# A change to a kernel

A Trainium2 kernel in Tile. Each change is traced through the code before it is run; then its result is given, and at the end why.

## The inputs

From the reference program:

~~~python
D_MODEL = 2048
BATCH = 1
SEQ = 2048
DEPTH = 1
D_MIX = D_MODEL
W_POOL = D_MIX // 2
W_LRU = D_MIX - W_POOL
POOL_WINDOWS = (2, 4, 8, 16)
N_POOL_GROUPS = len(POOL_WINDOWS)
POOL_GROUP = W_POOL // N_POOL_GROUPS
N_LRU_HEADS = 4
LRU_HEAD = W_LRU // N_LRU_HEADS
N_DIR = 2
CONV_WIDTH = 4
LRU_C = 8.0
EPS = 1e-6
kernel_name = "bidir_hybrid_pool_rglru_block"
_first_inputs = setup_inputs
_narrow_inputs = setup_inputs
~~~

The reference program's inputs, by name, type and shape:

~~~text
x: float32 [1, 2048, 2048]
c: float32 [1, 2048]
norm_g: float32 [1, 2048]
w_ada: float32 [1, 2048, 6144]
b_ada: float32 [1, 6144]
w_in: float32 [1, 2048, 4096]
b_in: float32 [1, 4096]
w_pool: float32 [1, 4, 256, 256]
b_pool: float32 [1, 4, 256]
pool_scale: float32 [1, 1024]
conv_w: float32 [1, 4, 1024]
conv_b: float32 [1, 1024]
w_gate: float32 [1, 2, 4, 256, 512]
b_gate: float32 [1, 2, 4, 512]
lru_lambda: float32 [1, 2, 1024]
out_norm_pool_g: float32 [1, 1024]
out_norm_lru_g: float32 [1, 1024]
w_out: float32 [1, 2048, 2048]
b_out: float32 [1, 2048]
final_norm_g: float32 [2048]
~~~

## The kernel

This version passes the check below.

~~~python
from collections import defaultdict
from contextlib import ExitStack
import concourse.bass as bass
import concourse.tile as tile
from concourse import mybir
from concourse._compat import with_exitstack
F32 = mybir.dt.float32
F32R = mybir.dt.float32r
AF = mybir.ActivationFunctionType
ALU = mybir.AluOpType
D = 2048
S = 2048
EPS = 1e-6
TB = 512
PAD = 8
WINDOWS = (2, 4, 8, 16)
GROUPS = [("L", 0), ("P", 3), ("L", 1), ("L", 2), ("P", 2), ("L", 3), ("P", 1), ("P", 0)]
PAIRS = [1, 4, 6, 7, 0, 2, 3, 5]
_sizes = [("norm_g", 16), ("b_ada", 48), ("b_in", 32), ("b_pool", 8), ("pool_scale", 8), ("conv_w", 32),
          ("conv_b", 8), ("b_gate", 32), ("lam", 16), ("gn_pool", 8), ("gn_lru", 8)]
VO = {}
_o = 0
for _n, _m in _sizes:
    VO[_n] = _o
    _o += _m
NV = _o
EO = {}
_o = 128
for _w in WINDOWS:
    EO[_w] = _o
    _o += _w - 1
NC = _o
@with_exitstack
def layer(ctx: ExitStack, tc: tile.TileContext, xc, xn, c, wada, win, wgate, wpool, wout, vecs, consts, bout, fng, out):
    nc = tc.nc
    pool = lambda name, bufs, **kw: ctx.enter_context(tc.tile_pool(name=name, bufs=bufs, **kw))
    one = pool("one", 1)
    s_p = pool("s", 8)
    m_p = pool("m", 3)
    raw_p = pool("raw", 7)
    big_p = pool("big", 8)
    tmp_p = pool("tmp", 10)
    gw_p = pool("gw", 1)
    uch_p = pool("uch", 1)
    dram = pool("dram", 1, space=bass.MemoryType.DRAM)
    ps_m = pool("ps_m", 5, space=bass.MemoryType.PSUM)
    ps_x = pool("ps_x", 3, space=bass.MemoryType.PSUM)
    def raw(name):
        return raw_p.tile([128, 2, TB], F32, tag="raw", name=name)
    def tmp(name):
        return tmp_p.tile([128, TB + 16], F32, tag="tmp", name=name)
    def big(name):
        return big_p.tile([128, S + 2 * PAD], F32, tag="big", name=name)
    def pm():
        return ps_m.tile([128, TB], F32, tag="pm", name="pm")
    def px():
        return ps_x.tile([128, TB], F32, tag="px", name="px")
    load = nc.sync.dma_start
    store = nc.sync.dma_start
    act = nc.scalar.activation
    vtt = nc.vector.tensor_tensor
    stt = nc.vector.scalar_tensor_tensor
    ptt = nc.gpsimd.tensor_tensor
    vec = one.tile([128, NV], F32, name="vec")
    cst = one.tile([128, NC], F32, name="cst")
    ones = one.tile([128, 128], F32, name="ones")
    epsc = one.tile([128, 1], F32, name="epsc")
    mod = one.tile([128, 48], F32, name="mod")
    sc = one.tile([128, 16], F32, name="sc")
    shv = one.tile([128, 16], F32, name="shv")
    gcol = one.tile([128, 16], F32, name="gcol")
    bias = one.tile([128, 8, 4], F32, name="bias")
    sp8 = one.tile([128, 16], F32, name="sp8")
    sp4 = one.tile([128, 16], F32, name="sp4")
    pbias = one.tile([128, 8], F32, name="pbias")
    carry = one.tile([128, 2, 2], F32, name="carry")
    ssq = one.tile([128, 16, 4], F32, name="ssq")
    rst = one.tile([128, 16], F32, name="rst")
    def V(name, i, n=1):
        return vec[:, VO[name] + i:VO[name] + i + n]
    gscr = [[dram.tile([128, 2, TB], F32, name=f"gs{g}_{t}") for t in range(4)] for g in range(8)]
    hscr = [[dram.tile([128, 2, TB], F32, name=f"hs{g}_{t}") for t in range(4)] for g in range(4)]
    yscr = [[dram.tile([128, 2, TB], F32, name=f"ys{g}_{t}") for t in range(4)] for g in range(8)]
    rscr = [dram.tile([128, TB], F32, name=f"rs{t}") for t in range(4)]
    bg = defaultdict(list)
    def at(t, fn, *a):
        bg[t].append((fn, a))
    NT1 = 256
    NT = 384
    def where1(t):
        g, i = divmod(t, 32)
        if g == 0 and i < 16:
            return 0, i % 2, i // 2
        return g, i // 8, i % 8
    def where2(t):
        i = t - NT1
        return i // 32, i // 8 % 4, i % 8
    S_t = {}
    M_t = {}
    xraw = {}
    wraw = {}
    yraw = {}
    xacc = {}
    def m_load(t):
        if t >= NT:
            return
        r = raw("xr")
        if t < NT1:
            g, tb, p = where1(t)
            load(out=r, in_=xc[tb, p])
        else:
            tb, dc, p = where2(t)
            load(out=r, in_=wout[p, dc])
        xraw[t] = r
    def m_split(t):
        if t >= NT:
            return
        r = xraw.pop(t)
        m = m_p.tile([128, 2, 2, TB], F32R, tag="m", name="m")
        mf = m.bitcast(F32)
        act(out=m[:, 0], in_=r, func=AF.Copy)
        vtt(out=m[:, 1], in0=r, in1=mf[:, 0], op=ALU.subtract)
        M_t[t] = m
        if t < 32:
            g, tb, p = where1(t)
            if tb % 2 == 0 and p == 0:
                xacc["t"] = big("xacc")
            a = xacc["t"][:, tb % 2 * 1024:tb % 2 * 1024 + 1024].rearrange("p (j t) -> p j t", j=2)
            if p == 0:
                act(out=a, in_=r, func=AF.Square)
            else:
                act(out=r, in_=r, func=AF.Square)
                ptt(out=a, in0=a, in1=r, op=ALU.add)
            if p == 7:
                ptt(out=a[:, 0], in0=a[:, 0], in1=a[:, 1], op=ALU.add)
                xacc[tb] = a[:, 0]
    def w_load(g, p):
        r = raw("wr")
        load(out=r, in_=win[g, p])
        wraw[g, p] = r
    cacc = {}
    def c_acc(g, p, r):
        if p == 0:
            cacc[g] = tmp("cacc")
        a = cacc[g][:, :TB]
        for j in range(2):
            k = 2 * p + j
            if k == 0:
                nc.vector.tensor_scalar(out=a, in0=r[:, j], scalar1=shv[:, 0:1], scalar2=None, op0=ALU.mult)
            else:
                stt(out=a, in0=r[:, j], scalar=shv[:, k:k + 1], in1=a, op0=ALU.mult, op1=ALU.add)
    def c_fin(g):
        a = cacc.pop(g)
        ps = px()
        for n in range(4):
            nc.tensor.matmul(out=ps[:, n:n + 1], lhsT=a[:, n * 128:(n + 1) * 128], rhs=ones[:, 0:1], start=True, stop=True)
        vtt(out=bias[:, g], in0=ps[:, 0:4], in1=V("b_in", 4 * g, 4), op=ALU.add)
    def w_split(g, p, with_c):
        r = wraw.pop((g, p))
        s = s_p.tile([128, 2, 2, TB], F32R, tag="s", name="s")
        sf = s.bitcast(F32)
        for j in range(2):
            k = 2 * p + j
            act(out=s[:, 0, j], in_=r[:, j], func=AF.Copy, scale=sc[:, k:k + 1])
            stt(out=s[:, 1, j], in0=r[:, j], scalar=sc[:, k:k + 1], in1=sf[:, 0, j], op0=ALU.mult, op1=ALU.subtract)
        if with_c:
            c_acc(g, p, r)
        S_t[g, p] = s
    def y_load(tb, p):
        r = raw("yr")
        load(out=r, in_=yscr[PAIRS[p]][tb])
        yraw[tb, p] = r
    def y_split(tb, p):
        r = yraw.pop((tb, p))
        s = s_p.tile([128, 2, 2, TB], F32R, tag="s", name="s")
        sf = s.bitcast(F32)
        rn = sq[GROUPS[PAIRS[p]][0]][:, tb * TB:(tb + 1) * TB]
        for j in range(2):
            vtt(out=r[:, j], in0=r[:, j], in1=rn, op=ALU.mult)
        act(out=s[:, 0], in_=r, func=AF.Copy)
        vtt(out=s[:, 1], in0=r, in1=sf[:, 0], op=ALU.subtract)
        S_t[8 + tb, p] = s
    def mm3(ps, a, asl, b, j, first, last, jb=None):
        nc.tensor.matmul(out=ps, lhsT=a[:, 0, j, asl], rhs=b[:, 0, j], start=first, stop=False)
        nc.tensor.matmul(out=ps, lhsT=a[:, 0, j, asl], rhs=b[:, 1, j], start=False, stop=False)
        nc.tensor.matmul(out=ps, lhsT=a[:, 1, j, asl], rhs=b[:, 0, j], start=False, stop=last)
    ada_t = {}
    cact = {}
    def make_cact():
        t = big("cact")[:, :D]
        load(out=t, in_=c.broadcast_to([128, D]))
        cact["t"] = t
    def cact_silu():
        act(out=cact["t"], in_=cact["t"], func=AF.Silu)
    def ada_load(i):
        t = big("ada")[:, :D]
        load(out=t, in_=wada[i])
        ada_t[i] = t
    def ada_dot(i):
        t = ada_t.pop(i)
        nc.vector.tensor_tensor_reduce(out=t, in0=t, in1=cact["t"], op0=ALU.mult, op1=ALU.add, scale=1.0, scalar=0.0,
                                       accum_out=mod[:, i:i + 1])
    def scale_fin(p):
        sl = slice(2 * p, 2 * p + 2)
        v = sc[:, sl]
        vtt(out=v, in0=mod[:, 16 + 2 * p:18 + 2 * p], in1=V("b_ada", 16 + 2 * p, 2), op=ALU.add)
        stt(out=v, in0=v, scalar=1.0, in1=V("norm_g", 2 * p, 2), op0=ALU.add, op1=ALU.mult)
    def shift_fin(i):
        vtt(out=shv[:, i:i + 1], in0=mod[:, i:i + 1], in1=V("b_ada", i), op=ALU.add)
    def rms_chain(src, n, dst):
        ps = px()
        nc.tensor.matmul(out=ps, lhsT=ones, rhs=src, start=True, stop=True)
        act(out=dst, in_=ps, func=AF.Sqrt, scale=1.0 / n, bias=epsc)
        nc.vector.reciprocal(out=dst, in_=dst)
    R_t = {}
    def x_rms(tb):
        r = tmp("rx")
        rms_chain(xacc.pop(tb), D, r[:, :TB])
        store(out=rscr[tb], in_=r[:, :TB])
        R_t[tb] = r
    def r_load(tb):
        r = tmp("rl")
        load(out=r[:, :TB], in_=rscr[tb])
        R_t[tb] = r
    u_t = {}
    g_t = {}
    sq = {}
    def u_alloc(g):
        u_t[g] = []
        for i in range(2):
            u = big(f"u{i}")
            nc.gpsimd.memset(u[:, 0:PAD], 0.0)
            nc.gpsimd.memset(u[:, PAD + S:], 0.0)
            u_t[g].append(u)
    def usl(tb):
        return slice(PAD + tb * TB, PAD + (tb + 1) * TB)
    def evac_raw(g, tb, banks):
        if g not in u_t:
            u_alloc(g)
        gr = raw("gr")
        for n, ps in enumerate(banks):
            dst = u_t[g][n][:, usl(tb)] if n < 2 else gr[:, n - 2]
            if n % 2 == 0:
                act(out=dst, in_=ps, func=AF.Copy)
            else:
                nc.vector.tensor_copy(dst, ps)
        g_t[g, tb] = gr
    def evac_fix(g, tb):
        r = R_t.pop(tb)[:, :TB]
        gr = g_t.pop((g, tb))
        for n in range(4):
            dst = u_t[g][n][:, usl(tb)] if n < 2 else gr[:, n - 2]
            ptt(out=dst, in0=dst, in1=r, op=ALU.mult)
        store(out=gscr[g][tb], in_=gr)
    def evac(g, tb, banks):
        if g not in u_t:
            u_alloc(g)
        r = R_t.pop(tb)[:, :TB]
        gr = raw("gr")
        for n, ps in enumerate(banks):
            dst = u_t[g][n][:, usl(tb)] if n < 2 else gr[:, n - 2]
            vtt(out=dst, in0=ps, in1=r, op=ALU.mult)
        store(out=gscr[g][tb], in_=gr)
    def add_bias(g, tb):
        for i in range(2):
            v = u_t[g][i][:, usl(tb)]
            act(out=v, in_=v, func=AF.Identity, bias=bias[:, g, i:i + 1])
    gw = {}
    gwr = {}
    def gw_load(h, d):
        gwr["r"] = raw("gwr")
        load(out=gwr["r"], in_=wgate[h, d])
    def gw_split():
        r = gwr.pop("r")
        w = gw_p.tile([128, 2, 2, TB], F32R, tag="gw", name="gw")
        act(out=w[:, 0], in_=r, func=AF.Copy)
        vtt(out=w[:, 1], in0=r, in1=w.bitcast(F32)[:, 0], op=ALU.subtract)
        gw["t"] = w
    def sq_alloc(kind):
        t = big("sq" + kind)[:, :S]
        nc.gpsimd.memset(t, 0.0)
        sq[kind] = t
    def lru_unit(g, h, d, tb, b, last):
        U = u_t[g]
        us = slice(PAD - 2 + tb * TB, PAD - 2 + (tb + 1) * TB)
        st = {}
        def conv():
            for i in range(2):
                q = 2 * h + i
                a = tmp("cv")[:, :TB]
                for k in range(4):
                    src = U[i][:, PAD - 2 + k + tb * TB:PAD - 2 + k + (tb + 1) * TB]
                    cw = V("conv_w", 8 * k + q)
                    if k == 0:
                        nc.vector.tensor_scalar(out=a, in0=src, scalar1=cw, scalar2=V("conv_b", q), op0=ALU.mult, op1=ALU.add)
                    else:
                        stt(out=a if k < 3 else U[i][:, us], in0=src, scalar=cw, in1=a, op0=ALU.mult, op1=ALU.add)
        def split():
            st["x"] = x = uch_p.tile([128, 2, 2, TB], F32R, tag="uch", name="uch")
            for i in range(2):
                act(out=x[:, 0, i], in_=U[i][:, us], func=AF.Copy)
                vtt(out=x[:, 1, i], in0=U[i][:, us], in1=x.bitcast(F32)[:, 0, i], op=ALU.subtract)
        def gates(i):
            for w in range(2):
                ps = px()
                m = 2 * w + i
                for j in range(2):
                    mm3(ps, gw["t"], slice(m * 128, (m + 1) * 128), st["x"], j, j == 0, j == 1)
                st["ps", w, i] = ps
        def sig(i):
            for w in range(2):
                v = tmp("ri"[w] + "g")[:, :TB]
                act(out=v, in_=st.pop(("ps", w, i)), func=AF.Sigmoid, bias=V("b_gate", (d * 4 + h) * 4 + 2 * w + i))
                st["ri"[w], i] = v
            ptt(out=st["i", i], in0=st["i", i], in1=U[i][:, us], op=ALU.mult)
        def expo():
            for i in range(2):
                q = d * 8 + 2 * h + i
                t = tmp("th")[:, :TB]
                act(out=t, in_=st["r", i], func=AF.Tanh, scale=sp4[:, q:q + 1])
                st["t", i] = t
            for i in range(2):
                q = d * 8 + 2 * h + i
                act(out=st["r", i], in_=st["r", i], func=AF.Exp, scale=sp8[:, q:q + 1])
        def scan():
            for i in range(2):
                act(out=st["t", i], in_=st["t", i], func=AF.Sqrt)
            if d == 0:
                st["h"] = raw("hf")
            for i in range(2):
                a, t, bx = st["r", i], st["t", i], st["i", i]
                stt(out=t, in0=a, scalar=1.0, in1=t, op0=ALU.add, op1=ALU.mult)
                vtt(out=bx, in0=bx, in1=t, op=ALU.mult)
                first = tb == (0 if d == 0 else 3)
                init = 0.0 if first else carry[:, d, i:i + 1]
                if d == 0:
                    o = st["h"][:, i]
                    nc.vector.tensor_tensor_scan(out=o, data0=a, data1=bx, initial=init, op0=ALU.mult, op1=ALU.add)
                    end = o[:, TB - 1:TB]
                else:
                    o = t
                    nc.vector.tensor_tensor_scan(out=o[:, ::-1], data0=a[:, ::-1], data1=bx[:, ::-1], initial=init,
                                                 op0=ALU.mult, op1=ALU.add)
                    end = o[:, 0:1]
                if tb != (3 if d == 0 else 0):
                    nc.vector.tensor_copy(carry[:, d, i:i + 1], end)
            if d == 0:
                store(out=hscr[h][tb], in_=st["h"])
        def reload():
            st["hf"] = raw("hl")
            load(out=st["hf"], in_=hscr[h][tb])
            st["g"] = raw("gl")
            load(out=st["g"], in_=gscr[g][tb])
        def merge():
            hf, gr = st["hf"], st["g"]
            for i in range(2):
                ptt(out=hf[:, i], in0=hf[:, i], in1=st["t", i], op=ALU.add)
                act(out=gr[:, i], in_=gr[:, i], func=AF.Silu, bias=bias[:, g, 2 + i:3 + i])
            for i in range(2):
                stt(out=gr[:, i], in0=hf[:, i], scalar=V("gn_lru", 2 * h + i), in1=gr[:, i], op0=ALU.mult, op1=ALU.mult)
                act(out=hf[:, i], in_=hf[:, i], func=AF.Square)
                v = sq["L"][:, tb * TB:(tb + 1) * TB]
                ptt(out=v, in0=v, in1=hf[:, i], op=ALU.add)
            store(out=yscr[g][tb], in_=gr)
            if last:
                del u_t[g]
        if d == 0:
            at(b, conv)
        at(b, split)
        at(b + 1, gates, 0)
        at(b + 2, sig, 0)
        at(b + 2, gates, 1)
        at(b + 3, sig, 1)
        at(b + 3, expo)
        at(b + 4, scan)
        if d == 1:
            at(b + 3, reload)
            at(b + 5, merge)
    def pool_unit(g, q, tb, b, last):
        w = WINDOWS[q]
        lo = w // 2
        hi = w - lo - 1
        st = {}
        def sums():
            if tb == 0:
                r = raw("pwr")
                load(out=r[:, :, :256], in_=wpool[q])
                pw = raw_p.tile([128, 2, 2, 256], F32R, tag="raw", name="pw")
                act(out=pw[:, 0], in_=r[:, :, :256], func=AF.Copy)
                vtt(out=pw[:, 1], in0=r[:, :, :256], in1=pw.bitcast(F32)[:, 0], op=ALU.subtract)
                gw["p"] = pw
            U = u_t[g]
            st["x"] = x = uch_p.tile([128, 2, 2, TB], F32R, tag="uch", name="uch")
            for i in range(2):
                t = tmp("pt")
                n = TB + w - 2
                o = PAD + tb * TB - lo
                eng = vtt
                eng(out=t[:, :n], in0=U[i][:, o:o + n], in1=U[i][:, o + 1:o + 1 + n], op=ALU.add)
                k = 2
                while k < w:
                    n -= k
                    eng(out=t[:, :n], in0=t[:, :n], in1=t[:, k:k + n], op=ALU.add)
                    k *= 2
                t = t[:, :TB]
                if tb == 0:
                    vtt(out=t[:, :lo], in0=t[:, :lo], in1=cst[:, EO[w]:EO[w] + lo], op=ALU.mult)
                if tb == 3 and hi:
                    vtt(out=t[:, TB - hi:], in0=t[:, TB - hi:], in1=cst[:, EO[w] + lo:EO[w] + lo + hi], op=ALU.mult)
                stt(out=t, in0=t, scalar=1.0 / w, in1=U[i][:, usl(tb)], op0=ALU.mult, op1=ALU.subtract)
                act(out=x[:, 0, i], in_=t, func=AF.Copy)
                vtt(out=x[:, 1, i], in0=t, in1=x.bitcast(F32)[:, 0, i], op=ALU.subtract)
            if last:
                del u_t[g]
        def mix():
            for m in range(2):
                ps = px()
                for j in range(2):
                    mm3(ps, gw["p"], slice(m * 128, (m + 1) * 128), st["x"], j, j == 0, j == 1)
                st["ps", m] = ps
            st["g"] = raw("gl")
            load(out=st["g"], in_=gscr[g][tb])
        def fin():
            gr = st["g"]
            for m in range(2):
                c_ = 2 * q + m
                y = tmp("py")[:, :TB]
                act(out=y, in_=st.pop(("ps", m)), func=AF.Identity, scale=V("pool_scale", c_), bias=pbias[:, c_:c_ + 1])
                st["y", m] = y
            for m in range(2):
                act(out=gr[:, m], in_=gr[:, m], func=AF.Silu, bias=bias[:, g, 2 + m:3 + m])
            for m in range(2):
                y = st["y", m]
                stt(out=gr[:, m], in0=y, scalar=V("gn_pool", 2 * q + m), in1=gr[:, m], op0=ALU.mult, op1=ALU.mult)
                act(out=y, in_=y, func=AF.Square)
                v = sq["P"][:, tb * TB:(tb + 1) * TB]
                ptt(out=v, in0=v, in1=y, op=ALU.add)
            store(out=yscr[g][tb], in_=gr)
        at(b, sums)
        at(b + 1, mix)
        at(b + 2, fin)
    def softplus():
        t = tmp("sp")
        lam = V("lam", 0, 16)
        e, s, s2, q = (t[:, 16 * i:16 * i + 16] for i in range(4))
        act(out=e, in_=lam, func=AF.Abs)
        act(out=e, in_=e, func=AF.Exp, scale=-1.0)
        nc.vector.tensor_scalar(out=s, in0=e, scalar1=2.0, scalar2=None, op0=ALU.add)
        nc.vector.reciprocal(out=s, in_=s)
        vtt(out=s, in0=s, in1=e, op=ALU.mult)
        vtt(out=s2, in0=s, in1=s, op=ALU.mult)
        nc.vector.tensor_scalar(out=q, in0=s2, scalar1=2.0 / 17, scalar2=2.0 / 15, op0=ALU.mult, op1=ALU.add)
        for k in (13, 11, 9, 7, 5, 3, 1):
            vtt(out=q, in0=q, in1=s2, op=ALU.mult)
            nc.vector.tensor_scalar(out=q, in0=q, scalar1=2.0 / k, scalar2=None, op0=ALU.add)
        vtt(out=q, in0=q, in1=s, op=ALU.mult)
        nc.vector.tensor_scalar(out=e, in0=lam, scalar1=-1.0, scalar2=0.0, op0=ALU.mult, op1=ALU.max)
        vtt(out=q, in0=q, in1=e, op=ALU.add)
        nc.vector.tensor_scalar(out=sp8, in0=q, scalar1=-8.0, scalar2=None, op0=ALU.mult)
        nc.vector.tensor_scalar(out=sp4, in0=q, scalar1=4.0, scalar2=None, op0=ALU.mult)
        vtt(out=pbias, in0=V("b_pool", 0, 8), in1=V("pool_scale", 0, 8), op=ALU.mult)
    o_t = {}
    fin = {}
    def o_load(tb, t):
        o = big("o")[:, :D]
        load(out=o, in_=xn[(4 * tb + t) * 128:(4 * tb + t + 1) * 128])
        o_t[tb, t] = o
    def o_add(tb, t):
        o = o_t[tb, t]
        ptt(out=o, in0=o, in1=fin["gb"], op=ALU.add)
    def rows_load():
        fin["gb"] = gw_p.tile([128, D], F32, tag="gw", name="gb")
        load(out=fin["gb"], in_=bout.broadcast_to([128, D]))
        fin["fg"] = uch_p.tile([128, D], F32, tag="uch", name="fg")
        load(out=fin["fg"], in_=fng.broadcast_to([128, D]))
    def gate_rows(i):
        if i == 0:
            fin["gate"] = big("gate")[:, :D]
        t = tmp("dg")
        for j in range(4):
            k = 4 * i + j
            nc.vector.tensor_scalar(out=t[:, j * 128:(j + 1) * 128], in0=cst[:, 0:128], scalar1=gcol[:, k:k + 1], scalar2=None,
                                    op0=ALU.mult)
        ps = px()
        nc.tensor.matmul(out=ps, lhsT=ones, rhs=t[:, :TB], start=True, stop=True)
        nc.vector.tensor_copy(fin["gate"][:, i * TB:(i + 1) * TB], ps)
        if i == 3:
            ptt(out=fin["gb"], in0=fin["gb"], in1=fin["gate"], op=ALU.mult)
    def out_evac(tb, dc, banks):
        ds = slice(dc * TB, (dc + 1) * TB)
        for t, ps in enumerate(banks):
            v = tmp("ov")[:, :TB]
            o = o_t[tb, t]
            vtt(out=v, in0=ps, in1=fin["gate"][:, ds], op=ALU.mult)
            vtt(out=o[:, ds], in0=o[:, ds], in1=v, op=ALU.add)
            act(out=v, in_=o[:, ds], func=AF.Square, accum_out=ssq[:, 4 * tb + t, dc:dc + 1])
    def out_row(tb, t):
        i = 4 * tb + t
        o = o_t.pop((tb, t))
        s = ssq[:, i]
        r = rst[:, i:i + 1]
        vtt(out=s[:, 0:2], in0=s[:, 0:2], in1=s[:, 2:4], op=ALU.add)
        vtt(out=r, in0=s[:, 0:1], in1=s[:, 1:2], op=ALU.add)
        act(out=r, in_=r, func=AF.Sqrt, scale=1.0 / D, bias=epsc)
        nc.vector.reciprocal(out=r, in_=r)
        stt(out=o, in0=o, scalar=r, in1=fin["fg"], op0=ALU.mult, op1=ALU.mult)
        store(out=out[i * 128:(i + 1) * 128], in_=o)
    LA = 5
    for i in range(16):
        at(12 + i, ada_load, i)
        at(16 + i, ada_dot, i)
        at(16 + i, shift_fin, i)
    at(20, softplus)
    at(15, x_rms, 0)
    at(16, evac_fix, 0, 0)
    at(16, x_rms, 1)
    at(17, evac_fix, 0, 1)
    at(22, x_rms, 2)
    at(30, x_rms, 3)
    def c_again(g, p):
        c_acc(g, p, wraw.pop((g, p)))
    for g, b in ((0, 33), (1, 42)):
        for p in range(8):
            at(b + p - 3, w_load, g, p)
            at(b + p, c_again, g, p)
        at(b + 8, c_fin, g)
    for tb in range(4):
        at(42, add_bias, 0, tb)
        at(max(52, 32 + 8 * tb + 8), add_bias, 1, tb)
    for g in range(2, 8):
        at(32 * g, c_fin, g)
        for tb in range(4):
            at(32 * g + 8 * tb + 8, add_bias, g, tb)
    for g in range(1, 8):
        for tb in range(4):
            at(32 * g + 8 * tb + 4, r_load, tb)
    at(98, make_cact)
    at(102, cact_silu)
    for i in range(16):
        at(102 + 2 * i, ada_load, 32 + i)
        at(103 + 2 * i, ada_dot, 32 + i)
    def gate_fin():
        vtt(out=gcol, in0=mod[:, 32:48], in1=V("b_ada", 32, 16), op=ALU.add)
    at(134, gate_fin)
    L_START = {0: (43, 68), 2: (98, 123), 3: (149, 174), 5: (200, 225)}
    at(68, sq_alloc, "L")
    at(70, sq_alloc, "P")
    for g, (f, r) in L_START.items():
        h = GROUPS[g][1]
        at(f - 3, gw_load, h, 0)
        at(f, gw_split)
        at(r - 3, gw_load, h, 1)
        at(r, gw_split)
    P_START = {1: (71, 77, 83, 89), 4: (164, 170, 177, 183), 6: (209, 221, 228, 234), 7: (240, 246, 250, 256)}
    units = []
    for g, (f, r) in L_START.items():
        for i in range(4):
            units.append((f + 6 * i, "L", g, 0, i, False))
            units.append((r + 6 * i, "L", g, 1, 3 - i, i == 3))
    for g, bs in P_START.items():
        for tb, b in enumerate(bs):
            units.append((b, "P", g, 0, tb, tb == 3))
    for tb in range(4):
        for i in range(4):
            at(NT1 + 32 * tb + 3 + i, o_load, tb, i)
            at(NT1 + 32 * tb + 4 + i, o_add, tb, i)
    def start_unit(u):
        b, kind, g, d, tb, last = u
        if kind == "L":
            lru_unit(g, GROUPS[g][1], d, tb, b, last)
        else:
            pool_unit(g, GROUPS[g][1], tb, b, last)
    rn_at = [(246, 0, "P"), (250, 0, "L")] + [(256 + 2 * tb + k, tb, kind) for tb in (1, 2, 3) for k, kind in enumerate("PL")]
    def rn(tb, kind):
        v = sq[kind][:, tb * TB:(tb + 1) * TB]
        rms_chain(v, S // 2, v)
    for t, tb, kind in rn_at:
        at(t, rn, tb, kind)
    at(258, rows_load)
    for i in range(4):
        at(258 + i // 2, gate_rows, i)
    nc.gpsimd.memset(ones, 1.0)
    nc.gpsimd.memset(epsc, EPS)
    make_cact()
    load(out=vec, in_=vecs)
    ada_load(16)
    ada_load(17)
    w_load(0, 0)
    m_load(0)
    m_load(1)
    ada_load(18)
    ada_load(19)
    load(out=cst, in_=consts)
    cact_silu()
    def s_step(p):
        ada_dot(16 + 2 * p)
        ada_dot(17 + 2 * p)
        scale_fin(p)
        w_split(0, p, False)
    s_step(0)
    m_split(0)
    m_split(1)
    banks = {}
    for t in range(NT):
        if t < 16:
            if t % 2 == 0:
                p = t // 2
                if p + 1 < 8:
                    w_load(0, p + 1)
                m_load(t + 2)
                m_load(t + 3)
                if p + 2 < 8:
                    ada_load(16 + 2 * p + 4)
                    ada_load(16 + 2 * p + 5)
            if t >= 14:
                m_load(t + 4)
        else:
            m_load(t + 4)
        if t < NT1:
            g, tb, p = where1(t)
            key = (g, tb)
            sk = g
            if t >= 24 and t % 32 >= 24 and g < 7:
                w_load(g + 1, p)
        else:
            tb, dc, p = where2(t)
            key = (8 + tb, dc)
            sk = 8 + tb
        if t < 14:
            if t % 2 == 0:
                s_step(t // 2 + 1)
        m_split(t + 2)
        if 25 <= t < NT1 and (t - 25) % 32 < 8 and (t - 25) // 32 < 7:
            w_split((t - 25) // 32 + 1, (t - 25) % 32, t >= 57)
        if t >= 249 and (t - 249) % 32 < 8 and (t - 249) // 32 < 4:
            y_load((t - 249) // 32, (t - 249) % 32)
            y_split((t - 249) // 32, (t - 249) % 32)
        if p == 0:
            if t == 0:
                banks[key] = [px(), px(), px(), pm()]
            else:
                banks[key] = [px(), px(), px(), pm()] if t >= NT1 and dc % 2 else [pm() for _ in range(4)]
        bk = banks[key]
        s, m = S_t[sk, p], M_t.pop(t)
        for n in range(4):
            for j in range(2):
                mm3(bk[n], s, slice(n * 128, (n + 1) * 128), m, j, p == 0 and j == 0, p == 7 and j == 1)
        if t >= NT1 and dc == 3 or t < NT1 and tb == 3:
            del S_t[sk, p]
        if p == 7:
            del banks[key]
            if t < 16:
                evac_raw(g, tb, bk)
            elif t < NT1:
                evac(g, tb, bk)
            else:
                out_evac(tb, dc, bk)
                if dc == 3:
                    for i in range(4):
                        out_row(tb, i)
        for u in units:
            if u[0] == t:
                start_unit(u)
        for fn, a in bg.pop(t, ()):
            fn(*a)
_INS = ["xc", "xn", "c", "wada", "win", "wgate", "wpool", "wout", "vecs", "consts", "bout", "fng"]
def _lay_out(x, c, norm_g, w_ada, b_ada, w_in, b_in, w_pool, b_pool, pool_scale, conv_w, conv_b, w_gate, b_gate,
             lru_lambda, out_norm_pool_g, out_norm_lru_g, w_out, b_out, final_norm_g):
    import numpy as np
    a = {}
    a["xn"] = x[0]
    a["xc"] = x[0].reshape(4, TB, 8, 2, 128).transpose(0, 2, 4, 3, 1)
    a["c"] = c
    a["wada"] = w_ada[0].T.reshape(48, 128, D)
    cols = []
    for kind, i in GROUPS:
        u = 1024 + 256 * i if kind == "L" else 256 * i
        cols += [slice(u, u + 256), slice(2048 + u, 2048 + u + 256)]
    w = np.concatenate([w_in[0][:, s] for s in cols], axis=1)
    a["win"] = w.reshape(8, 2, 128, 8, 512).transpose(3, 0, 2, 1, 4)
    bi = np.concatenate([b_in[0][s] for s in cols])
    a["wgate"] = w_gate[0].reshape(2, 4, 2, 128, 512).transpose(1, 0, 3, 2, 4)
    a["wpool"] = w_pool[0].reshape(4, 2, 128, 256).transpose(0, 2, 1, 3)
    rows = []
    for g in PAIRS:
        kind, i = GROUPS[g]
        r = 1024 + 256 * i if kind == "L" else 256 * i
        rows.append(w_out[0][r:r + 256].reshape(2, 128, 4, 512).transpose(2, 1, 0, 3))
    a["wout"] = np.stack(rows)
    parts = {"norm_g": norm_g, "b_ada": b_ada, "b_in": bi, "b_pool": b_pool, "pool_scale": pool_scale, "conv_w": conv_w,
             "conv_b": conv_b, "b_gate": b_gate, "lam": lru_lambda, "gn_pool": out_norm_pool_g, "gn_lru": out_norm_lru_g}
    a["vecs"] = np.concatenate([parts[n].reshape(m, 128).T for n, m in _sizes], axis=1)
    k = np.zeros((128, NC), np.float32)
    k[:, :128] = np.eye(128, dtype=np.float32)
    for w_ in WINDOWS:
        lo = w_ // 2
        hi = w_ - lo - 1
        for t in range(lo):
            k[:, EO[w_] + t] = w_ / (t + hi + 1)
        for t in range(hi):
            k[:, EO[w_] + lo + t] = w_ / (lo + hi - t)
    a["consts"] = k
    a["bout"] = b_out
    a["fng"] = final_norm_g.reshape(1, D)
    return {n: np.ascontiguousarray(v) for n, v in a.items()}
def kernel(**inputs):
    import concourse.bacc as bacc
    from concourse.bass_utils import run_bass_kernel_spmd
    nc = bacc.Bacc("TRN2", target_bir_lowering=False, num_devices=1, dynamic_dma_scratch_size=1024)
    laid = _lay_out(**inputs)
    arrays, args = {}, []
    for name in _INS:
        a = laid[name]
        arrays[f"in_{name}_dram"] = a
        args.append(nc.dram_tensor(f"in_{name}_dram", a.shape, mybir.dt.from_np(a.dtype), kind="ExternalInput").ap())
    args.append(nc.dram_tensor("out_0_dram", (S, D), F32, kind="ExternalOutput").ap())
    with tile.TileContext(nc) as tc:
        layer(tc, *args)
    r = run_bass_kernel_spmd(nc, [arrays], core_ids=[0])
    return r.results[0]["out_0_dram"].reshape(1, S, D)
~~~

## The check

Each version is built for the chip and then run in the instruction-level simulator with its race detector on. The run must end, and the outputs must be finite and agree with the reference within bounds. A version can fail by a data race, a semaphore race, a deadlock, NaN or inf, wrong values, a read of memory that it has not written, or a refusal by the build. The simulator fills memory that was never written with NaN and refuses most reads of bytes that still belong to an earlier tile. Tile gives a tile its slot at its first write; tiles of one tag take their slots in the order in which the code first writes them, while other ready work may be reordered; a deadlock over slots is found when the kernel is built.

## Change 1, to the kernel above

~~~diff
--- before.py
+++ after.py
@@ -60,7 +60,6 @@
     act = nc.scalar.activation
     vtt = nc.vector.tensor_tensor
     stt = nc.vector.scalar_tensor_tensor
-    ptt = nc.gpsimd.tensor_tensor
     vec = one.tile([128, NV], F32, name="vec")
     cst = one.tile([128, NC], F32, name="cst")
     ones = one.tile([128, 128], F32, name="ones")
@@ -69,7 +68,7 @@
     sc = one.tile([128, 16], F32, name="sc")
     shv = one.tile([128, 16], F32, name="shv")
     gcol = one.tile([128, 16], F32, name="gcol")
-    bias = one.tile([128, 8, 4], F32, name="bias")
+    bias = one.tile([128, 4], F32, name="bias")
     sp8 = one.tile([128, 16], F32, name="sp8")
     sp4 = one.tile([128, 16], F32, name="sp4")
     pbias = one.tile([128, 8], F32, name="pbias")
@@ -81,6 +80,7 @@
     gscr = [[dram.tile([128, 2, TB], F32, name=f"gs{g}_{t}") for t in range(4)] for g in range(8)]
     hscr = [[dram.tile([128, 2, TB], F32, name=f"hs{g}_{t}") for t in range(4)] for g in range(4)]
     yscr = [[dram.tile([128, 2, TB], F32, name=f"ys{g}_{t}") for t in range(4)] for g in range(8)]
+    xscr = [[dram.tile([128, 2, TB], F32, name=f"xs{t}_{p}") for p in range(8)] for t in range(4)]
     rscr = [dram.tile([128, TB], F32, name=f"rs{t}") for t in range(4)]
     bg = defaultdict(list)
     def at(t, fn, *a):
@@ -107,7 +107,7 @@
         r = raw("xr")
         if t < NT1:
             g, tb, p = where1(t)
-            load(out=r, in_=xc[tb, p])
+            load(out=r, in_=xc[tb, p] if g < 2 else xscr[tb][p])
         else:
             tb, dc, p = where2(t)
             load(out=r, in_=wout[p, dc])
@@ -116,55 +116,75 @@
         if t >= NT:
             return
         r = xraw.pop(t)
-        m = m_p.tile([128, 2, 2, TB], F32R, tag="m", name="m")
+        if 32 <= t < 64:
+            modulate(t, r)
+        if t == NT - 1:
+            m = big_p.tile([128, 2, 2, TB], F32R, tag="big", name="ml")
+        else:
+            m = m_p.tile([128, 2, 2, TB], F32R, tag="m", name="m")
         mf = m.bitcast(F32)
         act(out=m[:, 0], in_=r, func=AF.Copy)
         vtt(out=m[:, 1], in0=r, in1=mf[:, 0], op=ALU.subtract)
         M_t[t] = m
         if t < 32:
-            g, tb, p = where1(t)
-            if tb % 2 == 0 and p == 0:
-                xacc["t"] = big("xacc")
-            a = xacc["t"][:, tb % 2 * 1024:tb % 2 * 1024 + 1024].rearrange("p (j t) -> p j t", j=2)
-            if p == 0:
-                act(out=a, in_=r, func=AF.Square)
-            else:
-                act(out=r, in_=r, func=AF.Square)
-                ptt(out=a, in0=a, in1=r, op=ALU.add)
-            if p == 7:
-                ptt(out=a[:, 0], in0=a[:, 0], in1=a[:, 1], op=ALU.add)
-                xacc[tb] = a[:, 0]
+            squares(t, r)
+    def modulate(t, r):
+        g, tb, p = where1(t)
+        if p == 0:
+            r_load(tb)
+        rr = R_t[tb][:, :TB]
+        for j in range(2):
+            k = 2 * p + j
+            stt(out=r[:, j], in0=r[:, j], scalar=sc[:, k:k + 1], in1=rr, op0=ALU.mult, op1=ALU.mult)
+            act(out=r[:, j], in_=r[:, j], func=AF.Identity, bias=shv[:, k:k + 1])
+        store(out=xscr[tb][p], in_=r)
+    def squares(t, r):
+        g, tb, p = where1(t)
+        if tb % 2 == 0 and p == 0:
+            xacc["t"] = big("xacc")
+        a = xacc["t"][:, tb % 2 * 1024:tb % 2 * 1024 + 1024].rearrange("p (j t) -> p j t", j=2)
+        if p == 0:
+            act(out=a, in_=r, func=AF.Square)
+        else:
+            act(out=r, in_=r, func=AF.Square)
+            vtt(out=a, in0=a, in1=r, op=ALU.add)
+        if p == 7:
+            vtt(out=a[:, 0], in0=a[:, 0], in1=a[:, 1], op=ALU.add)
+            xacc[tb] = a[:, 0]
     def w_load(g, p):
         r = raw("wr")
         load(out=r, in_=win[g, p])
         wraw[g, p] = r
     cacc = {}
-    def c_acc(g, p, r):
+    def c_acc(p):
+        r = wraw.pop((0, p))
         if p == 0:
-            cacc[g] = tmp("cacc")
-        a = cacc[g][:, :TB]
+            cacc[0] = tmp("cacc")
+        a = cacc[0][:, :TB]
         for j in range(2):
             k = 2 * p + j
             if k == 0:
                 nc.vector.tensor_scalar(out=a, in0=r[:, j], scalar1=shv[:, 0:1], scalar2=None, op0=ALU.mult)
             else:
                 stt(out=a, in0=r[:, j], scalar=shv[:, k:k + 1], in1=a, op0=ALU.mult, op1=ALU.add)
-    def c_fin(g):
-        a = cacc.pop(g)
+    def c_fin():
+        a = cacc.pop(0)
         ps = px()
         for n in range(4):
             nc.tensor.matmul(out=ps[:, n:n + 1], lhsT=a[:, n * 128:(n + 1) * 128], rhs=ones[:, 0:1], start=True, stop=True)
-        vtt(out=bias[:, g], in0=ps[:, 0:4], in1=V("b_in", 4 * g, 4), op=ALU.add)
-    def w_split(g, p, with_c):
+        vtt(out=bias, in0=ps[:, 0:4], in1=V("b_in", 0, 4), op=ALU.add)
+    def w_split(g, p):
         r = wraw.pop((g, p))
         s = s_p.tile([128, 2, 2, TB], F32R, tag="s", name="s")
         sf = s.bitcast(F32)
-        for j in range(2):
-            k = 2 * p + j
-            act(out=s[:, 0, j], in_=r[:, j], func=AF.Copy, scale=sc[:, k:k + 1])
-            stt(out=s[:, 1, j], in0=r[:, j], scalar=sc[:, k:k + 1], in1=sf[:, 0, j], op0=ALU.mult, op1=ALU.subtract)
-        if with_c:
-            c_acc(g, p, r)
+        if g:
+            act(out=s[:, 0], in_=r, func=AF.Copy)
+            vtt(out=s[:, 1], in0=r, in1=sf[:, 0], op=ALU.subtract)
+        else:
+            for j in range(2):
+                v = sc[:, 2 * p + j:2 * p + j + 1]
+                act(out=s[:, 0, j], in_=r[:, j], func=AF.Copy, scale=v)
+                stt(out=s[:, 1, j], in0=r[:, j], scalar=v, in1=sf[:, 0, j], op0=ALU.mult, op1=ALU.subtract)
         S_t[g, p] = s
     def y_load(tb, p):
         r = raw("yr")
@@ -184,12 +204,53 @@
         nc.tensor.matmul(out=ps, lhsT=a[:, 0, j, asl], rhs=b[:, 0, j], start=first, stop=False)
         nc.tensor.matmul(out=ps, lhsT=a[:, 0, j, asl], rhs=b[:, 1, j], start=False, stop=False)
         nc.tensor.matmul(out=ps, lhsT=a[:, 1, j, asl], rhs=b[:, 0, j], start=False, stop=last)
+    def step(bk, sk, p, m, tiles, by_j=False):
+        s = S_t[sk, p]
+        for n, j in [(n, j) for j in range(2) for n in tiles] if by_j else [(n, j) for n in tiles for j in range(2)]:
+            mm3(bk[n], s, slice(n * 128, (n + 1) * 128), m, j, p == 0 and j == 0, p == 7 and j == 1)
     ada_t = {}
     cact = {}
+    H = D // 2
     def make_cact():
         t = big("cact")[:, :D]
         load(out=t, in_=c.broadcast_to([128, D]))
         cact["t"] = t
+    def first_halves():
+        t = cact["t"] = big("cact")[:, :D]
+        a = ada_t[16] = big("ada")[:, :D]
+        for h in range(2):
+            hs = slice(h * H, (h + 1) * H)
+            load(out=t[:, hs], in_=c[:, hs].broadcast_to([128, H]))
+            load(out=a[:, hs], in_=wada[16, :, hs])
+        load(out=vec, in_=vecs)
+        r = wraw[0, 0] = raw("wr")
+        x = xraw[0] = raw("xr")
+        for j in range(2):
+            load(out=r[:, j], in_=win[0, 0, :, j])
+            load(out=x[:, j], in_=xc[0, 0, :, j])
+            if j == 0:
+                ada_load(17)
+        for h in range(2):
+            hs = slice(h * H, (h + 1) * H)
+            act(out=t[:, hs], in_=t[:, hs], func=AF.Silu)
+            nc.vector.tensor_tensor_reduce(out=a[:, hs], in0=a[:, hs], in1=t[:, hs], op0=ALU.mult, op1=ALU.add, scale=1.0,
+                                           scalar=0.0, accum_out=mod[:, 16:17] if h == 0 else rst[:, 0:1])
+        vtt(out=mod[:, 16:17], in0=mod[:, 16:17], in1=rst[:, 0:1], op=ALU.add)
+        ada_t.pop(16)
+        s_t = S_t[0, 0] = s_p.tile([128, 2, 2, TB], F32R, tag="s", name="s")
+        m = M_t[0] = m_p.tile([128, 2, 2, TB], F32R, tag="m", name="m")
+        sf, mf = s_t.bitcast(F32), m.bitcast(F32)
+        for j in range(2):
+            if j:
+                ada_dot(17)
+            act(out=m[:, 0, j], in_=x[:, j], func=AF.Copy)
+            vtt(out=m[:, 1, j], in0=x[:, j], in1=mf[:, 0, j], op=ALU.subtract)
+            v = sc[:, j:j + 1]
+            vtt(out=v, in0=mod[:, 16 + j:17 + j], in1=V("b_ada", 16 + j), op=ALU.add)
+            stt(out=v, in0=v, scalar=1.0, in1=V("norm_g", j), op0=ALU.add, op1=ALU.mult)
+            act(out=s_t[:, 0, j], in_=r[:, j], func=AF.Copy, scale=v)
+            stt(out=s_t[:, 1, j], in0=r[:, j], scalar=v, in1=sf[:, 0, j], op0=ALU.mult, op1=ALU.subtract)
+        squares(0, x)
     def cact_silu():
         act(out=cact["t"], in_=cact["t"], func=AF.Silu)
     def ada_load(i):
@@ -240,31 +301,33 @@
         gr = raw("gr")
         for n, ps in enumerate(banks):
             dst = u_t[g][n][:, usl(tb)] if n < 2 else gr[:, n - 2]
-            if n % 2 == 0:
-                act(out=dst, in_=ps, func=AF.Copy)
-            else:
-                nc.vector.tensor_copy(dst, ps)
+            act(out=dst, in_=ps, func=AF.Copy)
         g_t[g, tb] = gr
     def evac_fix(g, tb):
         r = R_t.pop(tb)[:, :TB]
         gr = g_t.pop((g, tb))
         for n in range(4):
             dst = u_t[g][n][:, usl(tb)] if n < 2 else gr[:, n - 2]
-            ptt(out=dst, in0=dst, in1=r, op=ALU.mult)
+            vtt(out=dst, in0=dst, in1=r, op=ALU.mult)
         store(out=gscr[g][tb], in_=gr)
     def evac(g, tb, banks):
         if g not in u_t:
             u_alloc(g)
-        r = R_t.pop(tb)[:, :TB]
         gr = raw("gr")
         for n, ps in enumerate(banks):
             dst = u_t[g][n][:, usl(tb)] if n < 2 else gr[:, n - 2]
-            vtt(out=dst, in0=ps, in1=r, op=ALU.mult)
+            act(out=dst, in_=ps, func=AF.Identity, bias=V("b_in", 4 * g + n))
         store(out=gscr[g][tb], in_=gr)
-    def add_bias(g, tb):
+    def add_bias(tb):
         for i in range(2):
-            v = u_t[g][i][:, usl(tb)]
-            act(out=v, in_=v, func=AF.Identity, bias=bias[:, g, i:i + 1])
+            v = u_t[0][i][:, usl(tb)]
+            act(out=v, in_=v, func=AF.Identity, bias=bias[:, i:i + 1])
+    def silu(g, gr):
+        if g == 0:
+            for i in range(2):
+                act(out=gr[:, i], in_=gr[:, i], func=AF.Silu, bias=bias[:, 2 + i:3 + i])
+        else:
+            act(out=gr, in_=gr, func=AF.Silu)
     gw = {}
     gwr = {}
     def gw_load(h, d):
@@ -292,7 +355,7 @@
                     src = U[i][:, PAD - 2 + k + tb * TB:PAD - 2 + k + (tb + 1) * TB]
                     cw = V("conv_w", 8 * k + q)
                     if k == 0:
-                        nc.vector.tensor_scalar(out=a, in0=src, scalar1=cw, scalar2=V("conv_b", q), op0=ALU.mult, op1=ALU.add)
+                        act(out=a, in_=src, func=AF.Identity, scale=cw, bias=V("conv_b", q))
                     else:
                         stt(out=a if k < 3 else U[i][:, us], in0=src, scalar=cw, in1=a, op0=ALU.mult, op1=ALU.add)
         def split():
@@ -312,7 +375,7 @@
                 v = tmp("ri"[w] + "g")[:, :TB]
                 act(out=v, in_=st.pop(("ps", w, i)), func=AF.Sigmoid, bias=V("b_gate", (d * 4 + h) * 4 + 2 * w + i))
                 st["ri"[w], i] = v
-            ptt(out=st["i", i], in0=st["i", i], in1=U[i][:, us], op=ALU.mult)
+            vtt(out=st["i", i], in0=st["i", i], in1=U[i][:, us], op=ALU.mult)
         def expo():
             for i in range(2):
                 q = d * 8 + 2 * h + i
@@ -353,14 +416,14 @@
             load(out=st["g"], in_=gscr[g][tb])
         def merge():
             hf, gr = st["hf"], st["g"]
-            for i in range(2):
-                ptt(out=hf[:, i], in0=hf[:, i], in1=st["t", i], op=ALU.add)
-                act(out=gr[:, i], in_=gr[:, i], func=AF.Silu, bias=bias[:, g, 2 + i:3 + i])
+            silu(g, gr)
+            for i in range(2):
+                vtt(out=hf[:, i], in0=hf[:, i], in1=st["t", i], op=ALU.add)
             for i in range(2):
                 stt(out=gr[:, i], in0=hf[:, i], scalar=V("gn_lru", 2 * h + i), in1=gr[:, i], op0=ALU.mult, op1=ALU.mult)
                 act(out=hf[:, i], in_=hf[:, i], func=AF.Square)
                 v = sq["L"][:, tb * TB:(tb + 1) * TB]
-                ptt(out=v, in0=v, in1=hf[:, i], op=ALU.add)
+                vtt(out=v, in0=v, in1=hf[:, i], op=ALU.add)
             store(out=yscr[g][tb], in_=gr)
             if last:
                 del u_t[g]
@@ -427,14 +490,13 @@
                 y = tmp("py")[:, :TB]
                 act(out=y, in_=st.pop(("ps", m)), func=AF.Identity, scale=V("pool_scale", c_), bias=pbias[:, c_:c_ + 1])
                 st["y", m] = y
-            for m in range(2):
-                act(out=gr[:, m], in_=gr[:, m], func=AF.Silu, bias=bias[:, g, 2 + m:3 + m])
+            silu(g, gr)
             for m in range(2):
                 y = st["y", m]
                 stt(out=gr[:, m], in0=y, scalar=V("gn_pool", 2 * q + m), in1=gr[:, m], op0=ALU.mult, op1=ALU.mult)
                 act(out=y, in_=y, func=AF.Square)
                 v = sq["P"][:, tb * TB:(tb + 1) * TB]
-                ptt(out=v, in0=v, in1=y, op=ALU.add)
+                vtt(out=v, in0=v, in1=y, op=ALU.add)
             store(out=yscr[g][tb], in_=gr)
         at(b, sums)
         at(b + 1, mix)
@@ -467,7 +529,7 @@
         o_t[tb, t] = o
     def o_add(tb, t):
         o = o_t[tb, t]
-        ptt(out=o, in0=o, in1=fin["gb"], op=ALU.add)
+        vtt(out=o, in0=o, in1=fin["gb"], op=ALU.add)
     def rows_load():
         fin["gb"] = gw_p.tile([128, D], F32, tag="gw", name="gb")
         load(out=fin["gb"], in_=bout.broadcast_to([128, D]))
@@ -485,55 +547,46 @@
         nc.tensor.matmul(out=ps, lhsT=ones, rhs=t[:, :TB], start=True, stop=True)
         nc.vector.tensor_copy(fin["gate"][:, i * TB:(i + 1) * TB], ps)
         if i == 3:
-            ptt(out=fin["gb"], in0=fin["gb"], in1=fin["gate"], op=ALU.mult)
-    def out_evac(tb, dc, banks):
+            vtt(out=fin["gb"], in0=fin["gb"], in1=fin["gate"], op=ALU.mult)
+    def out_evac(tb, dc, banks, tiles):
         ds = slice(dc * TB, (dc + 1) * TB)
-        for t, ps in enumerate(banks):
+        for t in tiles:
             v = tmp("ov")[:, :TB]
             o = o_t[tb, t]
-            vtt(out=v, in0=ps, in1=fin["gate"][:, ds], op=ALU.mult)
+            vtt(out=v, in0=banks[t], in1=fin["gate"][:, ds], op=ALU.mult)
             vtt(out=o[:, ds], in0=o[:, ds], in1=v, op=ALU.add)
             act(out=v, in_=o[:, ds], func=AF.Square, accum_out=ssq[:, 4 * tb + t, dc:dc + 1])
-    def out_row(tb, t):
+    def out_row(tb, t, parts):
         i = 4 * tb + t
         o = o_t.pop((tb, t))
         s = ssq[:, i]
         r = rst[:, i:i + 1]
-        vtt(out=s[:, 0:2], in0=s[:, 0:2], in1=s[:, 2:4], op=ALU.add)
-        vtt(out=r, in0=s[:, 0:1], in1=s[:, 1:2], op=ALU.add)
+        vtt(out=s[:, 0:1], in0=s[:, 0:1], in1=s[:, 1:2], op=ALU.add)
+        vtt(out=s[:, 0:1], in0=s[:, 0:1], in1=s[:, 2:3], op=ALU.add)
+        vtt(out=r, in0=s[:, 0:1], in1=s[:, 3:4], op=ALU.add)
         act(out=r, in_=r, func=AF.Sqrt, scale=1.0 / D, bias=epsc)
         nc.vector.reciprocal(out=r, in_=r)
-        stt(out=o, in0=o, scalar=r, in1=fin["fg"], op0=ALU.mult, op1=ALU.mult)
-        store(out=out[i * 128:(i + 1) * 128], in_=o)
+        n = D // parts
+        for q in range(parts):
+            ds = slice(q * n, (q + 1) * n)
+            stt(out=o[:, ds], in0=o[:, ds], scalar=r, in1=fin["fg"][:, ds], op0=ALU.mult, op1=ALU.mult)
+            store(out=out[i * 128:(i + 1) * 128, ds], in_=o[:, ds])
     LA = 5
     for i in range(16):
-        at(12 + i, ada_load, i)
-        at(16 + i, ada_dot, i)
-        at(16 + i, shift_fin, i)
+        b = 17 + i * 4 // 3
+        at(b - 4, ada_load, i)
+        at(b, ada_dot, i)
+        at(b, shift_fin, i)
     at(20, softplus)
-    at(15, x_rms, 0)
-    at(16, evac_fix, 0, 0)
-    at(16, x_rms, 1)
-    at(17, evac_fix, 0, 1)
-    at(22, x_rms, 2)
-    at(30, x_rms, 3)
-    def c_again(g, p):
-        c_acc(g, p, wraw.pop((g, p)))
-    for g, b in ((0, 33), (1, 42)):
-        for p in range(8):
-            at(b + p - 3, w_load, g, p)
-            at(b + p, c_again, g, p)
-        at(b + 8, c_fin, g)
+    for tb, b in enumerate((17, 18, 24, 32)):
+        at(b, x_rms, tb)
+        at(b + 1 + tb % 2, evac_fix, 0, tb)
+    for p in range(8):
+        at(30 + p, w_load, 0, p)
+        at(33 + p, c_acc, p)
+    at(41, c_fin)
     for tb in range(4):
-        at(42, add_bias, 0, tb)
-        at(max(52, 32 + 8 * tb + 8), add_bias, 1, tb)
-    for g in range(2, 8):
-        at(32 * g, c_fin, g)
-        for tb in range(4):
-            at(32 * g + 8 * tb + 8, add_bias, g, tb)
-    for g in range(1, 8):
-        for tb in range(4):
-            at(32 * g + 8 * tb + 4, r_load, tb)
+        at(42, add_bias, tb)
     at(98, make_cact)
     at(102, cact_silu)
     for i in range(16):
@@ -563,7 +616,7 @@
     for tb in range(4):
         for i in range(4):
             at(NT1 + 32 * tb + 3 + i, o_load, tb, i)
-            at(NT1 + 32 * tb + 4 + i, o_add, tb, i)
+            at(NT1 + 32 * tb + 4 + i - (i > 2), o_add, tb, i)
     def start_unit(u):
         b, kind, g, d, tb, last = u
         if kind == "L":
@@ -576,29 +629,21 @@
         rms_chain(v, S // 2, v)
     for t, tb, kind in rn_at:
         at(t, rn, tb, kind)
-    at(258, rows_load)
+    at(257, rows_load)
     for i in range(4):
-        at(258 + i // 2, gate_rows, i)
+        at(257 + i // 2, gate_rows, i)
     nc.gpsimd.memset(ones, 1.0)
     nc.gpsimd.memset(epsc, EPS)
-    make_cact()
-    load(out=vec, in_=vecs)
-    ada_load(16)
-    ada_load(17)
-    w_load(0, 0)
-    m_load(0)
+    first_halves()
     m_load(1)
     ada_load(18)
     ada_load(19)
     load(out=cst, in_=consts)
-    cact_silu()
     def s_step(p):
         ada_dot(16 + 2 * p)
         ada_dot(17 + 2 * p)
         scale_fin(p)
-        w_split(0, p, False)
-    s_step(0)
-    m_split(0)
+        w_split(0, p)
     m_split(1)
     banks = {}
     for t in range(NT):
@@ -631,7 +676,7 @@
                 s_step(t // 2 + 1)
         m_split(t + 2)
         if 25 <= t < NT1 and (t - 25) % 32 < 8 and (t - 25) // 32 < 7:
-            w_split((t - 25) // 32 + 1, (t - 25) % 32, t >= 57)
+            w_split((t - 25) // 32 + 1, (t - 25) % 32)
         if t >= 249 and (t - 249) % 32 < 8 and (t - 249) // 32 < 4:
             y_load((t - 249) // 32, (t - 249) % 32)
             y_split((t - 249) // 32, (t - 249) % 32)
@@ -641,23 +686,27 @@
             else:
                 banks[key] = [px(), px(), px(), pm()] if t >= NT1 and dc % 2 else [pm() for _ in range(4)]
         bk = banks[key]
-        s, m = S_t[sk, p], M_t.pop(t)
-        for n in range(4):
-            for j in range(2):
-                mm3(bk[n], s, slice(n * 128, (n + 1) * 128), m, j, p == 0 and j == 0, p == 7 and j == 1)
-        if t >= NT1 and dc == 3 or t < NT1 and tb == 3:
+        if t < NT - 4:
+            step(bk, sk, p, M_t.pop(t), range(4), t == 0)
+        if t < NT - 4 and (t >= NT1 and dc == 3 or t < NT1 and tb == 3):
             del S_t[sk, p]
         if p == 7:
             del banks[key]
-            if t < 16:
+            if t < 32:
                 evac_raw(g, tb, bk)
             elif t < NT1:
                 evac(g, tb, bk)
-            else:
-                out_evac(tb, dc, bk)
+            elif t < NT - 1:
+                out_evac(tb, dc, bk, range(4))
                 if dc == 3:
                     for i in range(4):
-                        out_row(tb, i)
+                        at(t + 2 + i, out_row, tb, i, 1)
+            else:
+                for i in range(4):
+                    for q in range(4, 8):
+                        step(bk, sk, q, M_t[t - 7 + q], (i,))
+                    out_evac(tb, dc, bk, (i,))
+                    out_row(tb, i, 4 if i == 3 else 2)
         for u in units:
             if u[0] == t:
                 start_unit(u)
~~~

### Trace

1. The hunks in diff order.
 - `ptt` goes; its uses become `vtt`.
 - `bias` shrinks to [128, 4], and DRAM tiles `xscr[4][8]` are added.
 - `m_load` reads `xscr` for g >= 2.
 - `m_split` calls `modulate` for 32 <= t < 64 and puts its last tile `ml` in tag `big`. The squares move to `squares`.
 - `c_acc`/`c_fin` serve group 0 only, and `w_split` scales only for g = 0.
 - `step` and `first_halves` are new. `evac_raw` uses ScalarE, `evac` adds `b_in`, and `silu` is shared.
 - `out_evac`/`out_row` take tile lists and parts.
 - The schedule of `ada_load`, `ada_dot`, `shift_fin`, `x_rms`, `evac_fix`, `o_add`, `rows_load` and `gate_rows` moves.
 - The last four steps are deferred to t = 383.

2. `ptt` uses: `squares`, `evac_fix`, `sig`, `merge`, pool `fin`, `o_add` and `gate_rows` all show `vtt`. The two-input operands are SBUF tiles starting at partition 0, legal on VectorE. Names close.

3. `first_halves`: `cact` and `ada` are loaded in halves of 1024 before Silu and the reduce. `mod[:,16:17]` and `rst[:,0:1]` each get an accumulator output before the add. `rst` column 0 is reused only by `out_row`, whose first instruction on it is a write. `vec` is loaded before `V("b_ada", 16 + j)`, and `ada_dot(17)` runs at j = 1 before `mod[:,17]` is read. S_t[0,0] and M_t[0] are both complete before t = 0.

4. `step(..., t == 0)` with `by_j`: the order is j = 0 over four banks, then j = 1. Each bank receives `first` only at p = 0, j = 0, and no other group opens in that bank. The zero region is one whole bank, as the Trainium skill's PSUM page states; each [128, 512] fp32 tile fills its own bank, so no clear reaches a neighbour.

5. Group 0 normalisation: `evac_raw` runs for tb 0..3 at t = 14, 15, 23, 31. `x_rms` runs at 17, 18, 24, 32 and `evac_fix` at 18, 20, 25, 34. `squares(31)` runs at iteration 29, before `x_rms(3)` at 32. `c_acc(p)` runs at 33 + p and `c_fin` at 41. `add_bias` follows at 42 and the first conv at 43. In order throughout.

6. `modulate` and `rr`: `m_split(t + 2)` at iteration 30 handles t = 32, which is (g, tb, p) = (1, 0, 0), and calls `r_load(0)`. `rscr[0]` was stored at 17. `r_load(3)` comes from `m_split(56)` at iteration 54, after `x_rms(3)` at 32 and after `evac_fix` popped its R_t entry at 34. Closed by `if p == 0: r_load(tb)`.

7. `modulate` and `shv`: does every shift column exist when read? The writer is `at(b, shift_fin, i)` with `b = 17 + i * 4 // 3`. The reader is `bias=shv[:, k:k + 1]` with k = 2p and 2p + 1, traced at iteration 30 + p through `m_split(t + 2)`. Within an iteration, `m_split(t + 2)` precedes `for fn, a in bg.pop(t, ())`, so the writer needs b < 30 + p.
 - p = 0: i = 0, 1 give b = 17, 18, against iteration 30.
 - p = 5: i = 11 gives 17 + 44 // 3 = 31, against 35.
 - p = 6: i = 13 gives 17 + 52 // 3 = 34, against 36.
 - p = 7: i = 14 gives 17 + 56 // 3 = 35, against 37.
 - p = 7: i = 15 gives 17 + 60 // 3 = 37, against 37. Equal, not less.

8. Following iteration 37. `m_split(39)` runs; `where1(39)` gives g = 1, i = 7, so tb = 0 and p = 7. `modulate` at j = 1 issues `act(..., func=AF.Identity, bias=shv[:, 15:16])`. Only later in that iteration does bg[37] run `ada_dot(15)` and `shift_fin(15)`, the sole writer of column 15. No earlier whole-tile write of `shv` exists: the prologue memsets only `ones` and `epsc`. Tile's dependencies follow code order, so the later `shift_fin(15)` is ordered behind this read as a write after read. No reordering of ready work can reverse that.

9. Consequence: `shv` comes from `one`, a single slot of its own, so column 15 is memory never written, which holds NaN in the simulator. If nothing refused it, the read would poison `r[:, 1]`, then `xscr[0][7]` and every later group's matmul for tb = 0. Later blocks (tb = 1 from iteration 38) read a written column. The group 0 path, `c_acc(7)` at iteration 40, is unaffected.

10. `xscr` timing: the p, tb tile is stored at iteration 30 + 8tb + p and first loaded by `m_load(64 + 8tb + p)` at iteration 60 + 8tb + p. It is a tracked DRAM tile, so that order holds.

11. Does the build deadlock before that? `rows_load` at 257 precedes `mix` of the pool unit that began at 256, so `fg` (tag `uch`, one slot) waits for that unit's `x`. Its remaining readers are PE matmuls on `gw["p"]`, already in a raw slot, and px banks freed by VectorE and ScalarE; none needs `fg`. No cycle.

12. Slots at the end: m_p has 3 slots holding steps 380..382, and `ml` (8192 bytes) fits the 8256-byte `big` slot. There the live tiles are four `o`, `gate` and `ml`. `out_row` for tb = 2 runs at 353..356 against `o_load(3, i)` at 355..358; with `gate` and at most two `sq` tiles, 8 slots suffice. Raw at 31..34: `gr` awaits `evac_fix(0, 3)`, which needs only tmp and px work, so tiles drain.

13. Deferred tail: `step(bk, sk, q, M_t[t - 7 + q], (i,))` covers 380..383 with q = 7 setting stop; `S_t` entries are not deleted there. `o_add(tb, 3)` shares its iteration with `o_load(tb, 3)` but is registered after it.

14. Ranking: the single fault is the read of `shv` column 15 one list position before its only write. It is certain on every schedule, and no build refusal or slot cycle was found ahead of it. The forecast is a read of never-written memory.

Verdict before the run: it reads memory that it has not written, or goes out of bounds (chance of passing: 4 in 100).

### Result

The version read memory that it had not written, or went out of bounds.

~~~text
RuntimeError: Attempt to read data for sbuf tensor shv_93 (id: 12) accessed memory that's uninitialized
~~~

## Trying a fix

Steps 7 to 9 found this fault. The message's `shv_93` is the `shv` tile: iteration 37 reads its column 15 in `modulate` before `shift_fin(15)` is traced, because `b = 17 + i * 4 // 3` gives 37. The write is needed by iteration 36.

~~~diff
--- before.py
+++ after.py
@@ -574,5 +574,5 @@
     LA = 5
     for i in range(16):
-        b = 17 + i * 4 // 3
+        b = 16 + i * 4 // 3
         at(b - 4, ada_load, i)
         at(b, ada_dot, i)
~~~

Every shift column is now written at least one iteration before its first read: column 15 at 36 against 37. Loads, dots and shifts move together, so three `ada` tiles stay live. With `cact`, two `xacc` and two `u` tiles they fill the eight `big` slots, and `ada_load(3)` follows `ada_dot(0)` in iteration 16. The risk is a new slot cycle, or a second fault in the deferred tail that the first read hid. Chance of passing: 87 in 100.

The patched version passed the check.

The run confirms the cure: with `b = 16 + i * 4 // 3` the message is gone and no second fault shows; the patched version was not run on a chip. The patch moves the sixteen loads, dots and shifts of this loop one iteration earlier and gives up no part of the change. Column 15 is written one iteration ahead of its read. Tracing the `m_split(39)` call after the `bg` list of iteration 37 would also put the read after the write, at the price of touching the main loop; this was not run.

## Why change 1 failed

The deciding rule, a column must be written in code before it is read, comes from the code and the message. In the kernel before the change, `at(16 + i, shift_fin, i)` wrote column 15 at 31, and the `c_again` calls began to read columns from 33 on. A chip would be harmed too: by the code order, the last 128 channels of x's first block would get, for groups 1 to 7, whatever bytes lay in that column as their shift (not run).

The trace in hindsight. The forecast was right, and steps 7 and 8 decided it. Step 8's point that no earlier write covers column 15 of `shv` agrees with the message.

Step 14's "one list position before its only write" is inexact: the read is traced in `m_split(t + 2)`, ahead of the whole `bg` list of iteration 37, not at a position in it.

The result shows that the build ended, which settles step 11's deadlock doubt for the failing version. The patched version ran to the end, so no second fault stood behind this one in the slots of step 12 or the tail of step 13. The spread of NaN in step 9 was not run.

To carry over. When a change adds an earlier reader of columns that a schedule fills one by one, or moves their writes, compare each column's write with its first read, including the order of calls inside one iteration. Here the change did both, and only the last column came out too late.
